# Pool copies ordered one by one, separate index buffers for the two expert gathers, a new decode order on the tensor engine, and separate scratch for the gate sums

A Trainium2 kernel in raw Bass, reviewed for correctness before it was run.

## The reference

~~~python
import jax, jax.numpy as jnp
from jax import lax
import numpy as np
D_MODEL = 1024
BATCH = 1
SEQ = 512
DEPTH = 1
DEC_BATCH = 8
DEC_SEQ = 16
PAST_LEN = 256
CHUNK = 64
Q_BLOCK = 128
EPS = 1e-6
FOX_HEADS = 8
FOX_HEAD_DIM = 64
FOX_WIDTH = FOX_HEADS * FOX_HEAD_DIM
FORGET_BIAS_INIT = 2.0
MLA_HEADS = 8
MLA_NOPE_DIM = 64
MLA_ROPE_DIM = 32
MLA_V_DIM = 64
MLA_Q_LORA = 256
MLA_KV_LORA = 128
MLA_WIDTH = MLA_HEADS * MLA_V_DIM
ROPE_BASE = 10000.0
MIX_WIDTH = FOX_WIDTH + MLA_WIDTH
OFF_FQ = 0
OFF_FK = OFF_FQ + FOX_WIDTH
OFF_FV = OFF_FK + FOX_WIDTH
OFF_FF = OFF_FV + FOX_WIDTH
OFF_CQ = OFF_FF + FOX_HEADS
OFF_CKV = OFF_CQ + MLA_Q_LORA
OFF_KR = OFF_CKV + MLA_KV_LORA
IN_WIDTH = OFF_KR + MLA_ROPE_DIM
PEER_HEADS = 8
PEER_N_KEYS = 128
PEER_EXPERTS = PEER_N_KEYS * PEER_N_KEYS
PEER_KEY_DIM = 256
PEER_HALF = PEER_KEY_DIM // 2
PEER_TOPK = 16
PEER_TOK_BLOCK = 128
kernel_name = "fox_mla_peer_streaming_step"
F32 = jnp.float32
def _rmsnorm(x, g):
    xf = x.astype(F32)
    y = xf * lax.rsqrt(jnp.mean(xf * xf, axis=-1, keepdims=True) + EPS)
    return (y * g.astype(F32)).astype(x.dtype)
def _rope(x, pos):
    half = x.shape[-1] // 2
    inv = ROPE_BASE ** (-jnp.arange(half, dtype=F32) / half)
    ang = pos.astype(F32)[:, None] * inv[None, :]
    shape = (1, pos.shape[0]) + (1,) * (x.ndim - 3) + (half,)
    cos = jnp.cos(ang).reshape(shape)
    sin = jnp.sin(ang).reshape(shape)
    xf = x.astype(F32)
    x1, x2 = xf[..., :half], xf[..., half:]
    return jnp.concatenate([x1 * cos - x2 * sin, x1 * sin + x2 * cos], axis=-1).astype(x.dtype)
def _attend(q, k, v, q_pos, k_pos, c_q, c_k, chunk_causal):
    scale = q.shape[-1] ** -0.5
    s = jnp.einsum('bqhd,bkhd->bhqk', q, k, preferred_element_type=F32) * scale
    if c_q is not None:
        s = s + (jnp.transpose(c_q, (0, 2, 1))[..., :, None]
                 - jnp.transpose(c_k, (0, 2, 1))[..., None, :])
    if chunk_causal:
        mask = (k_pos[None, :] // CHUNK) <= (q_pos[:, None] // CHUNK)
    else:
        mask = k_pos[None, :] <= q_pos[:, None]
    s = jnp.where(mask, s, -jnp.inf)
    p = jax.nn.softmax(s, axis=-1)
    return jnp.einsum('bhqk,bkhd->bqhd', p.astype(v.dtype), v)
def _sweep(q, k, v, pos, c, chunk_causal):
    B, S = q.shape[0], q.shape[1]
    nb = S // Q_BLOCK
    def one(i):
        start = i * Q_BLOCK
        qb = lax.dynamic_slice_in_dim(q, start, Q_BLOCK, 1)
        pb = lax.dynamic_slice_in_dim(pos, start, Q_BLOCK, 0)
        cb = None if c is None else lax.dynamic_slice_in_dim(c, start, Q_BLOCK, 1)
        return _attend(qb, k, v, pb, pos, cb, c, chunk_causal)
    out = lax.map(one, jnp.arange(nb))
    return jnp.moveaxis(out, 0, 1).reshape(B, S, out.shape[-2], out.shape[-1])
def _peer(h, w_pq, sub_keys, peer_u, peer_v):
    T, D = h.shape
    pad = (-T) % PEER_TOK_BLOCK
    blocks = jnp.pad(h, ((0, pad), (0, 0))).reshape(-1, PEER_TOK_BLOCK, D)
    def one(xb):
        q = (xb @ w_pq).reshape(PEER_TOK_BLOCK, PEER_HEADS, PEER_KEY_DIM).astype(F32)
        q = q * lax.rsqrt(jnp.mean(q * q, axis=-1, keepdims=True) + EPS)
        s1 = jnp.einsum('thd,hnd->thn', q[..., :PEER_HALF], sub_keys[0].astype(F32))
        s2 = jnp.einsum('thd,hnd->thn', q[..., PEER_HALF:], sub_keys[1].astype(F32))
        v1, i1 = lax.top_k(s1, PEER_TOPK)
        v2, i2 = lax.top_k(s2, PEER_TOPK)
        cand = (v1[..., :, None] + v2[..., None, :]).reshape(PEER_TOK_BLOCK, PEER_HEADS, PEER_TOPK * PEER_TOPK)
        sv, si = lax.top_k(cand, PEER_TOPK)
        e = (jnp.take_along_axis(i1, si // PEER_TOPK, axis=-1) * PEER_N_KEYS
             + jnp.take_along_axis(i2, si % PEER_TOPK, axis=-1))
        g = jax.nn.softmax(sv, axis=-1).reshape(PEER_TOK_BLOCK, PEER_HEADS * PEER_TOPK)
        e = e.reshape(PEER_TOK_BLOCK, PEER_HEADS * PEER_TOPK)
        a = jnp.einsum('tkd,td->tk', peer_u[e], xb, preferred_element_type=F32)
        act = (jax.nn.gelu(a, approximate=False) * g).astype(peer_v.dtype)
        return jnp.einsum('tk,tkd->td', act, peer_v[e])
    out = lax.map(one, blocks).reshape(-1, D)
    return out[:T]
def _layer(x, pos, past, g_mix, w_in, b_f, g_q, w_uq, g_kv, w_ukv, w_o, g_ffn,
           w_pq, sub_keys, peer_u, peer_v):
    B, S, D = x.shape
    h = _rmsnorm(x, g_mix)
    z = h @ w_in
    fq = z[..., OFF_FQ:OFF_FK].reshape(B, S, FOX_HEADS, FOX_HEAD_DIM)
    fk = z[..., OFF_FK:OFF_FV].reshape(B, S, FOX_HEADS, FOX_HEAD_DIM)
    fv = z[..., OFF_FV:OFF_FF].reshape(B, S, FOX_HEADS, FOX_HEAD_DIM)
    flogf = jax.nn.log_sigmoid(z[..., OFF_FF:OFF_CQ].astype(F32) + b_f.astype(F32))
    cq = _rmsnorm(z[..., OFF_CQ:OFF_CKV], g_q)
    q = (cq @ w_uq).reshape(B, S, MLA_HEADS, MLA_NOPE_DIM + MLA_ROPE_DIM)
    q = jnp.concatenate([q[..., :MLA_NOPE_DIM], _rope(q[..., MLA_NOPE_DIM:], pos)], axis=-1)
    ckv = _rmsnorm(z[..., OFF_CKV:OFF_KR], g_kv)
    krope = _rope(z[..., OFF_KR:IN_WIDTH], pos)
    new_state = (fk, fv, flogf, ckv, krope)
    if past is None:
        fk_all, fv_all, logf_all, ckv_all, kr_all = new_state
        k_pos = pos
    else:
        pk, pv, plf, pckv, pkr = past
        fk_all = jnp.concatenate([pk, fk.astype(pk.dtype)], axis=1)
        fv_all = jnp.concatenate([pv, fv.astype(pv.dtype)], axis=1)
        logf_all = jnp.concatenate([plf.astype(F32), flogf], axis=1)
        ckv_all = jnp.concatenate([pckv, ckv.astype(pckv.dtype)], axis=1)
        kr_all = jnp.concatenate([pkr, krope.astype(pkr.dtype)], axis=1)
        k_pos = jnp.arange(pk.shape[1] + S, dtype=jnp.int32)
    L = fk_all.shape[1]
    c_all = jnp.cumsum(logf_all.astype(F32), axis=1)
    kv = (ckv_all @ w_ukv).reshape(B, L, MLA_HEADS, MLA_NOPE_DIM + MLA_V_DIM)
    mk = jnp.concatenate([kv[..., :MLA_NOPE_DIM],
                          jnp.broadcast_to(kr_all[:, :, None, :], (B, L, MLA_HEADS, MLA_ROPE_DIM)).astype(kv.dtype)],
                         axis=-1)
    mv = kv[..., MLA_NOPE_DIM:]
    if past is None:
        fo = _sweep(fq, fk_all, fv_all, pos, c_all, False)
        mo = _sweep(q, mk, mv, pos, None, True)
    else:
        fo = _attend(fq, fk_all, fv_all, pos, k_pos, c_all[:, L - S:], c_all, False)
        mo = _attend(q, mk, mv, pos, k_pos, None, None, True)
    o = jnp.concatenate([fo.reshape(B, S, FOX_WIDTH), mo.reshape(B, S, MLA_WIDTH).astype(fo.dtype)], axis=-1) @ w_o
    x = x + o
    h2 = _rmsnorm(x, g_ffn)
    x = x + _peer(h2.reshape(B * S, D), w_pq, sub_keys, peer_u, peer_v).reshape(B, S, D)
    return x, new_state
def setup_inputs(seed: int = 0) -> dict:
    key = jax.random.key(seed)
    ks = jax.random.split(key, 24)
    n = jax.random.normal
    D = D_MODEL
    return {
        "x_prompt": n(ks[0], (BATCH, SEQ, D), F32),
        "x_sample": n(ks[1], (DEC_BATCH, DEC_SEQ, D), F32),
        "cache_fox_k": n(ks[2], (DEPTH, DEC_BATCH, PAST_LEN, FOX_HEADS, FOX_HEAD_DIM), F32),
        "cache_fox_v": n(ks[3], (DEPTH, DEC_BATCH, PAST_LEN, FOX_HEADS, FOX_HEAD_DIM), F32),
        "cache_fox_logf": jax.nn.log_sigmoid(FORGET_BIAS_INIT + n(ks[4], (DEPTH, DEC_BATCH, PAST_LEN, FOX_HEADS), F32)),
        "cache_mla_ckv": n(ks[5], (DEPTH, DEC_BATCH, PAST_LEN, MLA_KV_LORA), F32),
        "cache_mla_krope": n(ks[6], (DEPTH, DEC_BATCH, PAST_LEN, MLA_ROPE_DIM), F32),
        "g_mix": 1.0 + 0.02 * n(ks[7], (DEPTH, D), F32),
        "w_in": n(ks[8], (DEPTH, D, IN_WIDTH), F32) * D ** -0.5,
        "b_f": FORGET_BIAS_INIT + 0.1 * n(ks[9], (DEPTH, FOX_HEADS), F32),
        "g_q": 1.0 + 0.02 * n(ks[10], (DEPTH, MLA_Q_LORA), F32),
        "w_uq": n(ks[11], (DEPTH, MLA_Q_LORA, MLA_HEADS * (MLA_NOPE_DIM + MLA_ROPE_DIM)), F32) * MLA_Q_LORA ** -0.5,
        "g_kv": 1.0 + 0.02 * n(ks[12], (DEPTH, MLA_KV_LORA), F32),
        "w_ukv": n(ks[13], (DEPTH, MLA_KV_LORA, MLA_HEADS * (MLA_NOPE_DIM + MLA_V_DIM)), F32) * MLA_KV_LORA ** -0.5,
        "w_o": n(ks[14], (DEPTH, MIX_WIDTH, D), F32) * MIX_WIDTH ** -0.5,
        "g_ffn": 1.0 + 0.02 * n(ks[15], (DEPTH, D), F32),
        "w_pq": n(ks[16], (DEPTH, D, PEER_HEADS * PEER_KEY_DIM), F32) * D ** -0.5,
        "peer_sub_keys": n(ks[17], (DEPTH, 2, PEER_HEADS, PEER_N_KEYS, PEER_HALF), F32) * PEER_HALF ** -0.5,
        "peer_u": n(ks[18], (DEPTH, PEER_EXPERTS, D), F32) * D ** -0.5,
        "peer_v": n(ks[19], (DEPTH, PEER_EXPERTS, D), F32) * PEER_HEADS ** -0.5,
        "g_final": 1.0 + 0.02 * n(ks[20], (D,), F32),
    }
def reference(x_prompt, x_sample, cache_fox_k, cache_fox_v, cache_fox_logf, cache_mla_ckv,
              cache_mla_krope, g_mix, w_in, b_f, g_q, w_uq, g_kv, w_ukv, w_o, g_ffn, w_pq,
              peer_sub_keys, peer_u, peer_v, g_final):
    pos_p = jnp.arange(x_prompt.shape[1], dtype=jnp.int32)
    past_len = cache_fox_k.shape[2]
    pos_s = past_len + jnp.arange(x_sample.shape[1], dtype=jnp.int32)
    yp, ys = x_prompt, x_sample
    st_p, st_s = [], []
    for l in range(DEPTH):
        lw = (g_mix[l], w_in[l], b_f[l], g_q[l], w_uq[l], g_kv[l], w_ukv[l], w_o[l], g_ffn[l],
              w_pq[l], peer_sub_keys[l], peer_u[l], peer_v[l])
        yp, new_p = _layer(yp, pos_p, None, *lw)
        past = (cache_fox_k[l], cache_fox_v[l], cache_fox_logf[l], cache_mla_ckv[l], cache_mla_krope[l])
        ys, new_s = _layer(ys, pos_s, past, *lw)
        st_p.append(new_p)
        st_s.append(new_s)
    y_prompt = _rmsnorm(yp, g_final)
    y_sample = _rmsnorm(ys, g_final)
    p_fox_k = jnp.stack([s[0] for s in st_p])
    p_fox_v = jnp.stack([s[1] for s in st_p])
    p_fox_logf = jnp.stack([s[2] for s in st_p])
    p_mla_ckv = jnp.stack([s[3] for s in st_p])
    p_mla_krope = jnp.stack([s[4] for s in st_p])
    s_fox_k = jnp.stack([s[0] for s in st_s])
    s_fox_v = jnp.stack([s[1] for s in st_s])
    s_fox_logf = jnp.stack([s[2] for s in st_s])
    s_mla_ckv = jnp.stack([s[3] for s in st_s])
    s_mla_krope = jnp.stack([s[4] for s in st_s])
    return (y_prompt, y_sample, p_fox_k, p_fox_v, p_fox_logf, p_mla_ckv, p_mla_krope,
            s_fox_k, s_fox_v, s_fox_logf, s_mla_ckv, s_mla_krope)
_drawn_inputs = setup_inputs
def setup_inputs(seed=0):
    import zlib
    import numpy as np
    out = dict(_drawn_inputs(seed))
    spreads = {}
    factors = {'g_mix': 2.823, 'g_q': 6.605, 'g_kv': 3.053, 'g_final': 8.645, 'g_ffn': 5.769}
    for name, (base, spread) in spreads.items():
        noise = np.random.default_rng([zlib.crc32(name.encode()), seed]).standard_normal(out[name].shape)
        drawn = base * np.exp(spread * noise) if base else spread * noise
        out[name] = __import__('jax').numpy.asarray(drawn.astype(out[name].dtype))
    for name, factor in factors.items():
        out[name] = (out[name] * factor).astype(out[name].dtype)
    return out
~~~

## The kernel before

This version failed with a data race:

~~~text
RaceCondition: Serialization hazard (Pool instruction with Q7 core 0 writing SBUF partitions 64-79 then Pool instruction with Q7 core 4 writing SBUF partitions 64-79): the earlier instruction is Pool instruction #12 and engine Pool is only synchronized with Pool instructions through #4 when the current instruction issues; two Q7 cores both reading, or both writing, the same 16 SBUF partitions at the same time can corrupt data and hang the Pool engine (seen on trn2 hardware). Make the Pool engine wait for the earlier instruction's completion before it issues the current one.
Earlier instruction:
I-301 :  PL TensorCopy out=[dt.float32@kmT_87_set+265728:[[4096, 32], [1, 512]]] in=[dt.float32@zT_63_set+164224:[[2560, 32], [512, 4], [1, 128]]]  update:S[kr_copied]++1
Current instruction:
I-302 :  PL Memset out=[dt.float32@qbd_91_set:[[4096, 128], [1, 4096]]] mode=Const constant=0  update:S[pool_chain]++1
~~~

Parts that the change does not touch are left out, as marked.

~~~python
from contextlib import ExitStack
import numpy as np
import concourse.bass as bass
from concourse import mybir
F32 = mybir.dt.float32
BF16 = mybir.dt.bfloat16
U32 = mybir.dt.uint32
ALU = mybir.AluOpType
ACT = mybir.ActivationFunctionType
AX = mybir.AxisListType
P = 128
D = 1024
KD = D // P
SEQ, DB, DS, PAST = 512, 8, 16, 256
TP = SEQ // P
T = TP + 1
NT = T * P
FH, HD = 8, 64
MH, NOPE, ROPE, VD = 8, 64, 32, 64
QL, KVL = 256, 128
L = PAST + DS
R_FF, R_CQ, R_CKV, R_KR = 0, FH, FH + QL, FH + QL + KVL
RW = R_KR + ROPE
FOX_SCALE = float(HD) ** -0.5
MLA_SCALE = float(NOPE + ROPE) ** -0.5
PH, NK, TK = 8, 128, 16
SEL = PH * TK
EPS = 1e-6
NEG = -1e30
XCHG = 4
GI = SEL // (2 * XCHG)
def peer_step_kernel(nc, t_in, t_out):
# ... lines 33 to 42 left out
    with ExitStack() as ctx:
        def sem(name):
            return ctx.enter_context(nc.semaphore(name))
# ... lines 46 to 136 left out
        k1 = Region(g_at)
        sw = k1("sw", [P, PH, 2, NK])
        sr = k1("sr", [P, PH, 2, NK])
        cand = k1("cand", [P, PH, TK, TK])
        candr = k1("candr", [P, PH, TK, TK])
        onehot = k1("onehot", [P, SEL, TK])
        v16 = k1("v16", [P, PH, 2, TK])
        i16 = k1("i16", [P, PH, 2, TK], U32)
        cv = k1("cv", [P, PH, TK])
        ci = k1("ci", [P, PH, TK], U32)
        hi = k1("hi", [P, SEL], U32)
        lo = k1("lo", [P, SEL], U32)
        e1 = k1("e1", [P, SEL])
        e2 = k1("e2", [P, SEL])
        iota = k1("iota", [P, TK])
        g1 = Region(g_at)
        ubuf = g1("ubuf", [P, 2, XCHG, D])
        gscr = g1("gscr", [P, D])
        yout = g1("yout", [P, D])
        ix = g1("ix", [P, 2, XCHG], U32)
        dots = g1("dots", [P, 2, XCHG])
        gelu = g1("gelu", [P, 2, XCHG])
        wts = g1("wts", [P, 2, XCHG])
        assert g1.at <= a_at
        vbuf = Region(v_at)("vbuf", [P, 2, XCHG, D])
        ps = ctx.enter_context(nc.psum_tensor("ps", [P, 8, 512], F32))
        x_loaded, c_loaded, wr_loaded, wk_loaded, wv_loaded, wq_loaded, wu_loaded = (
            sem(n) for n in ("x_loaded", "c_loaded", "wr_loaded", "wk_loaded", "wv_loaded", "wq_loaded", "wu_loaded"))
        squares, meansq, rms_ready, h_ready = (sem(n) for n in ("squares", "meansq", "rms_ready", "h_ready"))
        proj_done, proj_copied = sem("proj_done"), sem("proj_copied")
        ss_ready, rt_ready, ff_abs, ff_log, rows_ready = (
            sem(n) for n in ("ss_ready", "rt_ready", "ff_abs", "ff_log", "rows_ready"))
        state_stored = sem("state_stored")
        tr_done, tr_copied = sem("tr_done"), sem("tr_copied")
        nc_ready, ncs_ready, lfs_loaded = sem("nc_ready"), sem("ncs_ready"), sem("lfs_loaded")
        mq_done, mq_nope, mq_rope = sem("mq_done"), sem("mq_nope"), sem("mq_rope")
        mk_done, mk_copied, kr_copied = sem("mk_done"), sem("mk_copied"), sem("kr_copied")
        qp_done, qs_ready, qbd_ready = sem("qp_done"), sem("qs_ready"), sem("qbd_ready")
        s_done, max_ready, exp_done, p_ready = sem("s_done"), sem("max_ready"), sem("exp_done"), sem("p_ready")
        pt_done, pt_copied, pv_done, o_copied = sem("pt_done"), sem("pt_copied"), sem("pv_done"), sem("o_copied")
        batch_loaded = [sem("batch_loaded0"), sem("batch_loaded1")]
        new_keys = sem("new_keys")
        up_done = sem("up_done")
        wo_loaded, late_loaded, wpq_loaded = sem("wo_loaded"), sem("late_loaded"), [sem("wpq0"), sem("wpq1")]
        out_done, x2_ready, ss2_ready, rt2_ready, h2_ready = (
            sem(n) for n in ("out_done", "x2_ready", "ss2_ready", "rt2_ready", "h2_ready"))
        h2t_done, h2t_copied = sem("h2t_done"), sem("h2t_copied")
        pq_done, pq_copied, sc_done, rt3_ready, rs3_ready, sc_copied = (
            sem(n) for n in ("pq_done", "pq_copied", "sc_done", "rt3_ready", "rs3_ready", "sc_copied"))
        gate_in, gate_exp, topk_done = sem("gate_in"), sem("gate_exp"), sem("topk_done")
        idx_ready, idx_taken = sem("idx_ready"), sem("idx_taken")
        u_loaded = [sem("u_loaded0"), sem("u_loaded1")]
        v_loaded = [sem("v_loaded0"), sem("v_loaded1")]
        dots_done, gelu_done, acc_done = sem("dots_done"), sem("gelu_done"), sem("acc_done")
        ss3_ready, rt4_ready, y_ready, y_stored = (
            sem(n) for n in ("ss3_ready", "rt4_ready", "y_ready", "y_stored"))
        act_chain, dve_chain, dve_loop, pool_chain = (
            sem(n) for n in ("act_chain", "dve_chain", "dve_loop", "pool_chain"))
        tile_in = sem("tile_in")
        wait_carrier = sem("wait_carrier")
        UNITS = 64
        ALL = UNITS + 2 * DB
        def unit(n):
            pair, hh, i = n // 8, n // 4 % 2, n % 4
            return pair // 4, pair % 4, hh, i, (i + 1) * P
        def keys_of(n):
# ... lines 203 to 205 left out
        def _(sp):
            ld = sp.dma_start
            ld(hT[:], t_in["xT"]).then_inc(x_loaded, 16)
            for dst, name in ((ident, "ident"), (ones, "ones"), (gm, "gm"), (c_rope, "c_rope"), (c_rrow, "c_rrow"),
                              (cb, "cb"), (bfb, "bfb"), (gq, "gq"), (gkv, "gkv")):
                ld(dst[:], t_in[name]).then_inc(c_loaded, 16)
            ld(selh[0:FH], t_in["selh"]).then_inc(c_loaded, 16)
            ld(selb[0:DB * FH], t_in["selb"]).then_inc(c_loaded, 16)
            ld(wr[:], t_in["wr"]).then_inc(wr_loaded, 16)
            ld(wk[:], t_in["wk"]).then_inc(wk_loaded, 16)
            for dst, name in ((w_uq, "w_uq"), (w_uk, "w_uk"), (w_uv, "w_uv")):
                ld(dst[:], t_in[name]).then_inc(wu_loaded, 16)
            ld(w_ukT[0:NOPE], t_in["w_ukT"]).then_inc(wu_loaded, 16)
            sp.wait_ge(meansq, 1)
# ... lines 220 to 230 left out
            sp.wait_ge(tr_copied, 10)
            ld(lfs[0:64, 0:PAST], t_in["past_logf"]).then_inc(lfs_loaded, 16)
            new_logf = t_out["logf"][SEQ:NT].rearrange("(b q) h -> b h q", b=DB)
            for b in range(DB):
                ld(lfs[b * FH:(b + 1) * FH, PAST:L], new_logf[b], allow_slow_non_contiguous=True).then_inc(lfs_loaded, 16)
            def load_batch(b):
                s = b % 2
# ... lines 238 to 240 left out
                if b >= 2:
                    sp.wait_ge(pv_done, UNITS + 2 * (b - 2) + 2)
                q = batch_loaded[s]
                new = slice(SEQ + b * DS, SEQ + (b + 1) * DS)
                ld(kTs[:, s, :, 0:PAST], t_in["past_k"][b]).then_inc(q, 16)
                ld(vs[:, s], t_in["past_v"][b].rearrange("(j p) c -> p j c", p=P)).then_inc(q, 16)
                ld(vn[0:DS, s], t_out["fv"][new]).then_inc(q, 16)
                ld(ckTs[:, s, 0:PAST], t_in["past_ckvT"][b]).then_inc(q, 16)
                ld(krTs[64:96, s, 0:PAST], t_in["past_krT"][b]).then_inc(q, 16)
                ld(ckr[:, s], t_in["past_ckv"][b].rearrange("(j p) c -> p j c", p=P)).then_inc(q, 16)
                ld(ckn[0:DS, s], t_out["ckv"][new]).then_inc(q, 16)
            load_batch(0)
            load_batch(1)
            sp.wait_ge(pv_done, UNITS)
            ld(w_o[:], t_in["w_o"]).then_inc(wo_loaded, 16)
            for b in range(2, DB):
# ... lines 257 to 269 left out
            with sp.Fori(0, T) as t:
                sp.wait_ge(y_ready, t + 1)
                ld(t_out["y"][bass.ts(t, P)], yout[:]).then_inc(y_stored, 16)
                sp.wait_ge(y_stored, 16 * t + 16)
                sp.sem_inc(wait_carrier, 1)
        @block.gpsimd
        def _(pool):
            n = [0]
            def link(ins):
                n[0] += 1
                ins.then_inc(pool_chain, 1)
                pool.wait_ge(pool_chain, n[0])
            pool.wait_ge(tr_copied, 5)
            pool.wait_ge(proj_done, 23)
            for h in range(MH):
                nc.gpsimd.tensor_copy(kmT[64:96, h, :].rearrange("p (t k) -> p t k", t=TP),
                                      zT[64:96, 0:TP, 3, :]).then_inc(kr_copied, 1)
            link(nc.gpsimd.memset(qbd[:], 0.0))
            pool.wait_ge(proj_copied, 23)
            for c in range(4):
                for hh in range(2):
                    rows = slice(64 * hh, 64 * hh + 64)
                    nc.gpsimd.tensor_copy(qbd[rows, c, :, 2 * c + hh, :],
                                          fqT[rows, c, SEQ:NT].rearrange("p (b q) -> p b q", b=DB)).then_inc(qbd_ready, 1)
            for b in range(DB):
                s = b % 2
                new = slice(b * DS, (b + 1) * DS)
                if b == 0:
                    pool.wait_ge(state_stored, 16 * 5)
                    pool.wait_ge(qs_ready, 3)
                    pool.wait_ge(mk_copied, 8)
                    pool.wait_ge(tr_copied, 10)
                if b >= 2:
                    pool.wait_ge(pv_done, UNITS + 2 * (b - 2) + 2)
                nc.gpsimd.tensor_copy(kTs[:, s, :, PAST:L], kT[:, :, SEQ + b * DS:SEQ + (b + 1) * DS]).then_inc(new_keys, 1)
                nc.gpsimd.tensor_copy(ckTs[:, s, PAST:L], zT[:, TP, 2, new]).then_inc(new_keys, 1)
                nc.gpsimd.tensor_copy(krTs[64:96, s, PAST:L], zT[64:96, TP, 3, new]).then_inc(new_keys, 1)
            def gather(dst, table, half, s, done):
                nc.gpsimd.indirect_dma_start(
                    out=dst[:, half, s, :], out_offset=None, in_=t_in[table],
                    in_offset=bass.IndirectOffsetOnAxis(ix[:, half, s:s + 1], 0),
                    bounds_check=NK * NK - 1, oob_is_err=True, engine_sem=idx_taken).then_inc(done[half], 16)
            with pool.Fori(0, T) as t:
                with pool.Fori(0, GI) as j:
                    i2 = (t * GI + j) * 2
                    for half in range(2):
                        pool.wait_ge(idx_ready, i2 + half + 1)
                        pool.wait_ge(dots_done, i2 + half + 1)
                        pool.sem_inc(wait_carrier, 1)
                        for s in range(XCHG):
                            gather(ubuf, "peer_u", half, s, u_loaded)
                    for half in range(2):
                        pool.wait_ge(acc_done, i2 + half + 1)
                        pool.sem_inc(wait_carrier, 1)
                        for s in range(XCHG):
                            gather(vbuf, "peer_v", half, s, v_loaded)
        @block.scalar
        def _(act):
            n = [0]
            A = nc.scalar.activation
            def link(ins):
                n[0] += 1
                ins.then_inc(act_chain, 1)
                act.wait_ge(act_chain, n[0])
            act.wait_ge(x_loaded, 16)
            for k in range(KD):
                A(sq[:, k], hT[:, k], ACT.Square).then_inc(squares, 1)
            act.wait_ge(meansq, 1)
            act.wait_ge(dve_chain, 1)
            A(rmsb[:, 0:SEQ], ps[:, 0, :], ACT.Sqrt, scale=1.0 / D, bias=eps_col[:, 0:1]).then_inc(rms_ready, 1)
            A(rmsb[:, SEQ:NT], ps[:, 1, 0:P], ACT.Sqrt, scale=1.0 / D, bias=eps_col[:, 0:1]).then_inc(rms_ready, 1)
            def copy_projection(n):
                act.wait_ge(proj_done, n + 1)
                bank = ps[:, 2 + n % 4]
                if n < 5:
                    A(zr[:, n], bank[:, 0:RW], ACT.Copy).then_inc(proj_copied, 1)
                elif n < 10:
                    A(fk[:, n - 5], bank, ACT.Copy).then_inc(proj_copied, 1)
                elif n < 15:
                    A(fv[:, n - 10], bank, ACT.Copy).then_inc(proj_copied, 1)
                else:
                    c, part = divmod(n - 15, 2)
                    dst = fqT[:, c, SEQ:NT] if part else fqT[:, c, 0:SEQ]
                    A(dst, bank[:, 0:P] if part else bank, ACT.Copy, scale=FOX_SCALE).then_inc(proj_copied, 1)
            for n_ in range(10):
                copy_projection(n_)
# ... lines 356 to 363 left out
            for u in range(10):
                act.wait_ge(tr_done, u + 1)
                bank = ps[:, 6 + u % 2].rearrange("p (c k) -> p c k", c=4)
                if u < 5:
                    A(zT[:, u], bank, ACT.Copy).then_inc(tr_copied, 1)
                else:
                    A(kT[:, :, (u - 5) * P:(u - 4) * P], bank, ACT.Copy).then_inc(tr_copied, 1)
            for h in range(MH):
                b = 3 * (h % 2)
                act.wait_ge(mq_done, h + 1)
                A(qmT[0:NOPE, h, 0:SEQ], ps[0:NOPE, b], ACT.Copy, scale=MLA_SCALE)
                A(qmT[0:NOPE, h, SEQ:NT], ps[0:NOPE, b + 2, 0:P], ACT.Copy, scale=MLA_SCALE).then_inc(mq_nope, 1)
            for u in range(12):
                act.wait_ge(mk_done, u + 1)
                bank = ps[:, u % 4]
                if u < 8:
                    A(kmT[0:NOPE, u], bank[0:NOPE], ACT.Copy).then_inc(mk_copied, 1)
                else:
                    A(vm[:, u - 8], bank, ACT.Copy).then_inc(mk_copied, 1)
            for g in range(2):
                act.wait_ge(qp_done, g + 1)
                if g == 0:
                    act.wait_ge(rows_ready, 1)
                A(qps[:, :, 4 * g:4 * g + 4, :].rearrange("p b h q -> p h b q"),
                  ps[:, 4 + g].rearrange("p (h b q) -> p h b q", h=4, b=DB), ACT.Copy).then_inc(qs_ready, 1)
            act.wait_ge(mq_rope, MH)
            A(qrs[64:96].rearrange("p b h q -> p h b q"),
              qmT[64:96, :, SEQ:NT].rearrange("p h (b q) -> p h b q", b=DB), ACT.Copy).then_inc(qs_ready, 1)
            def exponentials(n):
                nk = keys_of(n)
# ... lines 394 to 398 left out
            def copy_transposed(n):
# ... lines 400 to 403 left out
                if n < UNITS:
                    nk = keys_of(n)
                    A(probT[:, n % 3, 0:nk], bank[:, 0:nk], ACT.Copy).then_inc(pt_copied, 1)
                else:
                    A(probT[:, n % 3, 0:PAST], bank[:, 0:PAST], ACT.Copy)
                    A(probT[0:DS, n % 3, PAST:PAST + P], bank[0:DS, PAST:PAST + P], ACT.Copy).then_inc(pt_copied, 1)
            for n_ in range(ALL + 2):
                if n_ < ALL:
# ... lines 412 to 414 left out
            for t in range(T):
# ... lines 416 to 418 left out
                for g in range(2):
                    act.wait_ge(h2t_done, 2 * t + g + 1)
                    A(h2T[:, 4 * g:4 * g + 4, t * P:(t + 1) * P],
                      ps[:, 4 + g].rearrange("p (c k) -> p c k", c=4), ACT.Copy).then_inc(h2t_copied, 1)
            def copy_queries(h):
                act.wait_ge(pq_done, h + 1)
# ... lines 425 to 433 left out
                    act.wait_ge(rs3_ready, h)
                A(small[:, 50:55], ps[:, 6, 0:T], ACT.Sqrt, scale=1.0 / (2 * P), bias=eps_col[:, 0:1]).then_inc(rt3_ready, 1)
                act.wait_ge(rs3_ready, h + 1)
                for t in range(T):
                    ins = A(sc[:, t, h], ps[:, 3 + t // 2, 256 * (t % 2):256 * (t % 2) + 256], ACT.Copy,
                            scale=small[:, 55 + t:56 + t])
                ins.then_inc(sc_copied, 1)
            copy_queries(0)
            for h in range(PH):
                if h + 1 < PH:
                    copy_queries(h + 1)
                copy_scores(h)
            with act.Fori(0, T) as t:
                act.wait_ge(gate_in, t + 1)
                A(cv[:], cv[:], ACT.Exp).then_inc(gate_exp, 1)
            def take_indices(first, half):
                A(ix[:, half], eidx[:, bass.ds(first, XCHG)], ACT.Copy).then_inc(idx_ready, 1)
            act.wait_ge(topk_done, T)
            take_indices(0, 0)
            take_indices(XCHG, 1)
            with act.Fori(0, T) as t:
                with act.Fori(0, GI) as j:
                    i = t * GI + j
                    for half in range(2):
                        act.wait_ge(dots_done, 2 * i + half + 3)
                        A(gelu[:, half], dots[:, half], ACT.Gelu).then_inc(gelu_done, 1)
                    for half in range(2):
                        act.wait_ge(idx_taken, 4 * XCHG * i + 3 * XCHG + XCHG * half)
                        take_indices((i + 1) * 2 * XCHG + XCHG * half, half)
                act.wait_ge(ss3_ready, t + 1)
                A(small[:, 61:62], small[:, 60:61], ACT.Sqrt, scale=1.0 / D, bias=eps_col[:, 0:1]).then_inc(rt4_ready, 1)
        @block.tensor
        def _(pe):
            mm, tr = nc.tensor.matmul, nc.tensor.transpose
            identb, fmask, mmask, nmask = cb[:, 0:P], cb[:, P:2 * P], cb[:, 2 * P:3 * P], cb[:, 3 * P:3 * P + DS]
            pe.wait_ge(c_loaded, 16 * 11)
            for k in range(KD):
                pe.wait_ge(squares, k + 1)
                mm(ps[:, 0, :], ones[:], sq[:, k, 0:SEQ], start=(k == 0), stop=(k == KD - 1))
                last = mm(ps[:, 1, 0:P], ones[:], sq[:, k, SEQ:NT], start=(k == 0), stop=(k == KD - 1))
            last.then_inc(meansq, 1)
            for n in range(23):
                if n >= 4:
                    pe.wait_ge(proj_copied, n - 3)
# ... lines 478 to 523 left out
            for u in range(12):
                if u >= 4:
                    pe.wait_ge(mk_copied, u - 3)
                if u < 8:
                    mm(ps[0:NOPE, u % 4], w_uk[:, u], zT[:, 0:TP, 2, :], start=True, stop=True).then_inc(mk_done, 1)
                else:
                    mm(ps[:, u % 4], zT[:, u - 8, 2, :], w_uv[:], start=True, stop=True).then_inc(mk_done, 1)
            for h in range(MH):
                last = mm(ps[:, 4 + h // 4, (h % 4) * P:(h % 4 + 1) * P], w_ukT[0:NOPE, h], qmT[0:NOPE, h, SEQ:NT],
# ... lines 533 to 535 left out
            def scores(n):
# ... lines 537 to 542 left out
                if n == 32:
                    pe.wait_ge(kr_copied, MH)
                if n < UNITS:
                    kind, c, hh, i, nk = unit(n)
                    h = 2 * c + hh
                    diag = bank[:, i * P:(i + 1) * P]
                    if kind == 0:
                        rows = slice(64 * hh, 64 * hh + 64)
                        mm(bank[:, 0:nk], fqT[rows, c, i * P:(i + 1) * P], kT[rows, c, 0:nk], start=True, stop=False)
                        mm(bank[:, 0:nk], selh[0:FH, h], ncT[0:FH, 0:nk], start=False, stop=False)
                        mm(diag, identb, fmask, start=False, stop=True).then_inc(s_done, 1)
                    else:
                        mm(bank[:, 0:nk], qmT[0:96, h, i * P:(i + 1) * P], kmT[0:96, h, 0:nk], start=True, stop=False)
                        mm(diag, identb, mmask, start=False, stop=True).then_inc(s_done, 1)
                    return
                b, kind = divmod(n - UNITS, 2)
                s = b % 2
                if kind == 0:
                    pe.wait_ge(batch_loaded[s], 16 * 7 * (b // 2 + 1))
                    pe.wait_ge(new_keys, 3 * (b + 1))
                    if b == 0:
                        pe.wait_ge(qbd_ready, 8)
                        pe.wait_ge(ncs_ready, 1)
                        pe.wait_ge(qs_ready, 3)
                    for c in range(4):
                        mm(bank[:, 0:L], qbd[:, c, b].rearrange("p h q -> p (h q)"), kTs[:, s, c], start=(c == 0), stop=False)
                    mm(bank[:, 0:L], selb[0:64, b], ncS[0:64], start=False, stop=False)
                    mm(bank[:, PAST:L], identb, nmask, start=False, stop=True).then_inc(s_done, 1)
                else:
                    mm(bank[:, 0:L], qps[:, b].rearrange("p h q -> p (h q)"), ckTs[:, s], start=True, stop=False)
                    mm(bank[:, 0:L], qrs[64:96, b].rearrange("p h q -> p (h q)"), krTs[64:96, s],
                       start=False, stop=True).then_inc(s_done, 1)
            def transpose_probabilities(n):
                pe.wait_ge(p_ready, n + 1)
# ... lines 577 to 582 left out
                last.then_inc(pt_done, 1)
            def values(n):
                pe.wait_ge(pt_copied, n + 1)
                pT = probT[:, n % 3]
# ... lines 587 to 600 left out
                s = b % 2
                pe.wait_ge(o_copied, 8 + m - 1)
                bank = ps[:, 5 + m % 2]
                for c in range(4 if kind == 0 else 1):
                    for k in range(3):
                        rows = slice(0, P if k < 2 else DS)
                        on = dict(start=(k == 0), stop=(k == 2))
                        if kind == 0:
                            v = vs[:, s, k, c * P:(c + 1) * P] if k < 2 else vn[0:DS, s, c * P:(c + 1) * P]
                            last = mm(bank[:, 32 * c:32 * c + 32], v, pT[rows, k * P + 32 * c:k * P + 32 * c + 32], **on)
                        else:
                            v = ckr[:, s, k] if k < 2 else ckn[0:DS, s]
                            last = mm(bank[:, 0:P], v, pT[rows, k * P:(k + 1) * P], **on)
                last.then_inc(pv_done, 1)
            for n in range(ALL + 3):
                if n < ALL:
                    scores(n)
                if 2 <= n < ALL + 2:
                    transpose_probabilities(n - 2)
                if n >= 3:
                    values(n - 3)
            pe.wait_ge(o_copied, 8 + 2 * DB)
            for h in range(MH):
                last = mm(ps[64 * (h % 2):64 * (h % 2) + 64, 7, (h // 2) * P:(h // 2 + 1) * P],
                          w_uv[:, h * VD:(h + 1) * VD], latT[:, h], start=True, stop=True)
            last.then_inc(up_done, 1)
            def project_out(t):
                if t == 0:
                    pe.wait_ge(wo_loaded, 16)
                    pe.wait_ge(o_copied, 8 + 2 * DB + 1)
                if t >= 2:
                    pe.wait_ge(x2_ready, t - 1)
                for j in range(2):
                    for c in range(8):
                        last = mm(ps[:, 2 * (t % 2) + j], oT[:, c, t * P:(t + 1) * P], w_o[:, c, j * 512:(j + 1) * 512],
# ... lines 636 to 687 left out
        def _(dve):
            V = nc.vector
# ... lines 690 to 699 left out
            for k in range(KD):
                V.scalar_tensor_tensor(out=hT[:, k], in0=hT[:, k], scalar=gm[:, k:k + 1], in1=rstdb[:],
                                       op0=ALU.mult, op1=ALU.mult).then_inc(h_ready, 1)
            dve.wait_ge(proj_copied, 5)
            for t in range(T):
# ... lines 705 to 729 left out
            V.scalar_tensor_tensor(out=krl[:, :, 0:FH], in0=x_ff, scalar=0.0, in1=krl[:, :, 16:24],
                                   op0=ALU.min, op1=ALU.subtract).then_inc(rows_ready, 1)
            dve.wait_ge(tr_copied, 5)
            dve.wait_ge(proj_done, 23)
# ... lines 734 to 738 left out
            for h in range(MH):
# ... lines 740 to 746 left out
                V.tensor_tensor(qmT[rr, h, 0:SEQ], t1, t2, ALU.add)
                V.tensor_tensor(qmT[rr, h, SEQ:NT], probT[rr, 0, 0:P], probT[rr, 1, 0:P], ALU.add).then_inc(mq_rope, 1)
                dve.wait_ge(mq_rope, h + 1)
            dve.wait_ge(lfs_loaded, 16 * (1 + DB))
            link(V.tensor_scalar(lfs[0:64], lfs[0:64], -1.0, None, ALU.mult))
            V.tensor_tensor_scan(ncS[0:64], prob[0:64, 1, 0:L], lfs[0:64], 0.0, ALU.mult, ALU.add).then_inc(ncs_ready, 1)
            dve.wait_ge(ncs_ready, 1)
            def row_max(n):
                dve.wait_ge(s_done, n + 1)
                V.tensor_reduce(small[:, 32 + n % 4:33 + n % 4], ps[:, n % 3, 0:keys_of(n)], AX.X, ALU.max,
                                negate=True).then_inc(max_ready, 1)
            def normalise(n):
                dve.wait_ge(exp_done, n + 1)
                q = small[:, 36 + n % 4:37 + n % 4]
                link(V.reciprocal(q, q))
                pr = prob[:, n % 4, 0:keys_of(n)]
                V.tensor_scalar(pr, pr, q, None, ALU.mult).then_inc(p_ready, 1)
            def copy_out(n):
                dve.wait_ge(pv_done, n + 1)
# ... lines 766 to 778 left out
                else:
                    if b == 0:
                        dve.wait_ge(wo_loaded, 16)
                    V.tensor_copy(latT[:, :, b * DS:(b + 1) * DS], bank.rearrange("p (h q) -> p h q", h=MH)).then_inc(o_copied, 1)
            for n_ in range(ALL + 4):
                if n_ < ALL:
# ... lines 785 to 792 left out
            for t in range(T):
                dve.wait_ge(out_done, t + 1)
                V.tensor_tensor(x2[:, t], x2[:, t], ps[:, 2 * (t % 2):2 * (t % 2) + 2].rearrange("p a b -> p (a b)"),
                                ALU.add).then_inc(x2_ready, 1)
                dve.wait_ge(x2_ready, t + 1)
                V.tensor_tensor_reduce(out=h2[:, t], in0=x2[:, t], in1=x2[:, t], scale=1.0, scalar=0.0, op0=ALU.mult,
                                       op1=ALU.add, accum_out=small[:, 40 + t:41 + t]).then_inc(ss2_ready, 1)
                dve.wait_ge(rt2_ready, t + 1)
                link(V.reciprocal(small[:, 45 + t:46 + t], small[:, 45 + t:46 + t]))
                V.scalar_tensor_tensor(out=h2[:, t], in0=x2[:, t], scalar=small[:, 45 + t:46 + t], in1=gffn[:],
                                       op0=ALU.mult, op1=ALU.mult).then_inc(h2_ready, 1)
            for h in range(PH):
                dve.wait_ge(rt3_ready, h + 1)
                if h >= 1:
                    dve.wait_ge(sc_copied, h)
                V.reciprocal(small[:, 55:60], small[:, 50:55]).then_inc(rs3_ready, 1)
            dve.wait_ge(sc_copied, PH)
            dve.wait_ge(h2_ready, T)
# ... lines 811 to 813 left out
            LINKS = 13
            with dve.Fori(0, T) as t:
                q = [0]
                def step(ins):
                    q[0] += 1
                    ins.then_inc(dve_loop, 1)
                    dve.wait_ge(dve_loop, t * LINKS + q[0])
                    dve.sem_inc(wait_carrier, 1)
                step(V.tensor_copy(sw[:].rearrange("p h c k -> p (h c k)"),
                                   sc[:].rearrange("p t h k -> p t (h k)")[:, bass.ds(t, 1), :].rearrange("p a k -> p (a k)")))
                def top16(src, rest, val, idx):
                    for s, v in zip(src, val):
                        ins = V.max(v[:, 0:8], s)
# ... lines 827 to 834 left out
                    for r_, v, i_ in zip(rest, val, idx):
                        ins = V.max_index(i_[:, 8:16], v[:, 8:16], r_)
                    step(ins)
                both = [(h, c) for h in range(PH) for c in range(2)]
                top16([sw[:, h, c] for h, c in both], [sr[:, h, c] for h, c in both],
                      [v16[:, h, c] for h, c in both], [i16[:, h, c] for h, c in both])
                a = v16[:, :, 0, :].unsqueeze(3).broadcast_to([P, PH, TK, TK])
                b_ = v16[:, :, 1, :].unsqueeze(2).broadcast_to([P, PH, TK, TK])
                step(V.tensor_tensor(cand[:], a, b_, ALU.add))
                flat = lambda x, h: x[:, h].rearrange("p a b -> p (a b)")
                top16([flat(cand, h) for h in range(PH)], [flat(candr, h) for h in range(PH)],
                      [cv[:, h] for h in range(PH)], [ci[:, h] for h in range(PH)])
                cflat = ci[:].rearrange("p h k -> p (h k)")
                V.tensor_scalar(hi[:], cflat, 4, None, ALU.logical_shift_right)
                V.tensor_scalar(lo[:], cflat, TK - 1, None, ALU.bitwise_and)
                V.tensor_copy(e1[:, 0:PH].unsqueeze(2), cv[:, :, 0:1])
                step(V.tensor_copy(e2[:, 0:PH].unsqueeze(2), cv[:, :, 0:1]))
                V.tensor_tensor(cv[:], cv[:], e2[:, 0:PH].unsqueeze(2).broadcast_to([P, PH, TK]), ALU.subtract).then_inc(gate_in, 1)
                for pos, c, e in ((hi, 0, e1), (lo, 1, e2)):
                    for h in range(PH):
                        pass
                    V.tensor_tensor(onehot[:], pos[:].unsqueeze(2).broadcast_to([P, SEL, TK]),
                                    iota[:].unsqueeze(1).broadcast_to([P, SEL, TK]), ALU.is_equal).then_inc(tile_in, 1)
                    dve.wait_ge(tile_in, t * 6 + 3 * c + 1)
                    V.tensor_tensor(onehot[:].rearrange("p (h k) j -> p h k j", h=PH), onehot[:].rearrange("p (h k) j -> p h k j", h=PH),
                                    i16[:, :, c, :].unsqueeze(2).broadcast_to([P, PH, TK, TK]), ALU.mult).then_inc(tile_in, 1)
                    dve.wait_ge(tile_in, t * 6 + 3 * c + 2)
                    V.tensor_reduce(e[:], onehot[:], AX.X, ALU.add).then_inc(tile_in, 1)
                    dve.wait_ge(tile_in, t * 6 + 3 * c + 3)
                V.scalar_tensor_tensor(out=eidx[:, bass.ds(t * SEL, SEL)], in0=e1[:], scalar=float(NK), in1=e2[:],
                                       op0=ALU.mult, op1=ALU.add)
                dve.wait_ge(gate_exp, t + 1)
                step(V.tensor_reduce(e1[:, 0:PH], cv[:], AX.X, ALU.add))
                step(V.reciprocal(e2[:, 0:PH], e1[:, 0:PH]))
                V.tensor_tensor(gate[:, bass.ds(t * SEL, SEL)].rearrange("p (h k) -> p h k", h=PH), cv[:],
                                e2[:, 0:PH].unsqueeze(2).broadcast_to([P, PH, TK]), ALU.mult).then_inc(topk_done, 1)
                assert q[0] == LINKS, q[0]
            V.memset(eidx[:, NT:NT + 2 * XCHG].bitcast(F32), 0.0)
            dve.wait_ge(topk_done, T)
            V.memset(gscr[:, 0:8], 0.0).then_inc(dots_done, 2)
            V.memset(gscr[:, 0:8], 0.0).then_inc(acc_done, 2)
            y_link = sem("y_link")
            XL = 2 * (XCHG + 1) - 2
            with dve.Fori(0, T) as t:
                row = lambda x: x[:, bass.ds(t, 1), :].rearrange("p a k -> p (a k)")
                with dve.Fori(0, GI) as j:
                    i = t * GI + j
                    for half in range(2):
                        dve.wait_ge(u_loaded[half], 16 * XCHG * i + 16 * XCHG)
                        for s in range(XCHG):
                            ins = V.scalar_tensor_tensor(out=ubuf[:, half, s], in0=ubuf[:, half, s], scalar=1.0, in1=row(h2),
                                                         op0=ALU.mult, op1=ALU.mult, accum_out=dots[:, half, s:s + 1])
                        ins.then_inc(dots_done, 1)
                    q = 0
                    for half in range(2):
                        dve.wait_ge(gelu_done, 2 * i + half + 1)
                        V.tensor_tensor(wts[:, half], gelu[:, half], gate[:, bass.ds(i * 2 * XCHG + XCHG * half, XCHG)],
                                        ALU.mult).then_inc(y_link, 1)
                        q += 1
                        dve.wait_ge(y_link, i * XL + q)
                        dve.wait_ge(v_loaded[half], 16 * XCHG * i + 16 * XCHG)
                        for s in range(XCHG):
                            ins = V.scalar_tensor_tensor(out=row(x2), in0=vbuf[:, half, s], scalar=wts[:, half, s:s + 1],
                                                         in1=row(x2), op0=ALU.mult, op1=ALU.add)
                            if s < XCHG - 1:
                                q += 1
                                ins.then_inc(y_link, 1)
                                dve.wait_ge(y_link, i * XL + q)
                        ins.then_inc(acc_done, 1)
                        dve.wait_ge(acc_done, 2 * i + half + 3)
                    assert q == XL
                dve.wait_ge(y_stored, t * 16)
                V.scalar_tensor_tensor(out=gscr[:], in0=row(x2), scalar=1.0, in1=row(x2), op0=ALU.mult, op1=ALU.mult,
                                       accum_out=small[:, 60:61]).then_inc(ss3_ready, 1)
                dve.wait_ge(rt4_ready, t + 1)
                V.reciprocal(small[:, 62:63], small[:, 61:62]).then_inc(tile_in, 1)
                dve.wait_ge(tile_in, T * 6 + t + 1)
                V.scalar_tensor_tensor(out=yout[:], in0=row(x2), scalar=small[:, 62:63], in1=gfin[:],
                                       op0=ALU.mult, op1=ALU.mult).then_inc(y_ready, 1)
def _rope_tables():
    half = ROPE // 2
    inv = (np.float32(10000.0) ** (-np.arange(half, dtype=np.float32) / np.float32(half))).astype(np.float32)
    pos = np.concatenate([np.arange(SEQ), np.tile(PAST + np.arange(DS), DB)]).astype(np.float32)
# ... lines 918 to 971 left out
_OUTS = {"y": (NT, D), "fk": (NT, FH * HD), "fv": (NT, FH * HD), "logf": (NT, FH), "ckv": (NT, KVL), "krope": (NT, ROPE)}
def kernel(**inputs):
# ... lines 974 to 977 left out
    for name, a in _arrays(inputs).items():
        a = np.ascontiguousarray(a)
        arrays[f"in_{name}"] = a
        t_in[name] = nc.dram_tensor(f"in_{name}", a.shape, mybir.dt.from_np(a.dtype), kind="ExternalInput").ap()
    for name, shape in _OUTS.items():
        t_out[name] = nc.dram_tensor(f"out_{name}", shape, F32, kind="ExternalOutput").ap()
# ... lines 984 to 992 left out
~~~

## The change

The change makes every GpSimd copy wait for its own completion, so no two Pool instructions on different cores overlap in the same partitions. It gives the `peer_u` and `peer_v` gathers their own index tiles, `ixu` and `ixv`, each refilled once the rows it fetched have arrived, so the next `u` gather can start early. In the decode part the tensor engine finishes the values of an older unit before it asks for the next batch's scores. The softmax sums of the expert gate move out of `e1` and `e2` into `gsum`.

~~~diff
--- before.py
+++ after.py
@@ -148,13 +148,15 @@
         lo = k1("lo", [P, SEL], U32)
         e1 = k1("e1", [P, SEL])
         e2 = k1("e2", [P, SEL])
         iota = k1("iota", [P, TK])
+        gsum = k1("gsum", [P, 3, PH])
         g1 = Region(g_at)
         ubuf = g1("ubuf", [P, 2, XCHG, D])
         gscr = g1("gscr", [P, D])
         yout = g1("yout", [P, D])
-        ix = g1("ix", [P, 2, XCHG], U32)
+        ixu = g1("ixu", [P, 2, XCHG], U32)
+        ixv = g1("ixv", [P, 2, XCHG], U32)
         dots = g1("dots", [P, 2, XCHG])
         gelu = g1("gelu", [P, 2, XCHG])
         wts = g1("wts", [P, 2, XCHG])
         assert g1.at <= a_at
@@ -183,9 +185,9 @@
         h2t_done, h2t_copied = sem("h2t_done"), sem("h2t_copied")
         pq_done, pq_copied, sc_done, rt3_ready, rs3_ready, sc_copied = (
             sem(n) for n in ("pq_done", "pq_copied", "sc_done", "rt3_ready", "rs3_ready", "sc_copied"))
         gate_in, gate_exp, topk_done = sem("gate_in"), sem("gate_exp"), sem("topk_done")
-        idx_ready, idx_taken = sem("idx_ready"), sem("idx_taken")
+        ixu_ready, ixv_ready = sem("ixu_ready"), sem("ixv_ready")
         u_loaded = [sem("u_loaded0"), sem("u_loaded1")]
         v_loaded = [sem("v_loaded0"), sem("v_loaded1")]
         dots_done, gelu_done, acc_done = sem("dots_done"), sem("gelu_done"), sem("acc_done")
         ss3_ready, rt4_ready, y_ready, y_stored = (
@@ -283,15 +285,17 @@
             pool.wait_ge(proj_done, 23)
             for h in range(MH):
                 nc.gpsimd.tensor_copy(kmT[64:96, h, :].rearrange("p (t k) -> p t k", t=TP),
                                       zT[64:96, 0:TP, 3, :]).then_inc(kr_copied, 1)
+                pool.wait_ge(kr_copied, h + 1)
             link(nc.gpsimd.memset(qbd[:], 0.0))
             pool.wait_ge(proj_copied, 23)
             for c in range(4):
                 for hh in range(2):
                     rows = slice(64 * hh, 64 * hh + 64)
                     nc.gpsimd.tensor_copy(qbd[rows, c, :, 2 * c + hh, :],
                                           fqT[rows, c, SEQ:NT].rearrange("p (b q) -> p b q", b=DB)).then_inc(qbd_ready, 1)
+                    pool.wait_ge(qbd_ready, 2 * c + hh + 1)
             for b in range(DB):
                 s = b % 2
                 new = slice(b * DS, (b + 1) * DS)
                 if b == 0:
@@ -300,30 +304,33 @@
                     pool.wait_ge(mk_copied, 8)
                     pool.wait_ge(tr_copied, 10)
                 if b >= 2:
                     pool.wait_ge(pv_done, UNITS + 2 * (b - 2) + 2)
-                nc.gpsimd.tensor_copy(kTs[:, s, :, PAST:L], kT[:, :, SEQ + b * DS:SEQ + (b + 1) * DS]).then_inc(new_keys, 1)
-                nc.gpsimd.tensor_copy(ckTs[:, s, PAST:L], zT[:, TP, 2, new]).then_inc(new_keys, 1)
-                nc.gpsimd.tensor_copy(krTs[64:96, s, PAST:L], zT[64:96, TP, 3, new]).then_inc(new_keys, 1)
-            def gather(dst, table, half, s, done):
+                for i, (dst, src) in enumerate(((kTs[:, s, :, PAST:L], kT[:, :, SEQ + b * DS:SEQ + (b + 1) * DS]),
+                                                (ckTs[:, s, PAST:L], zT[:, TP, 2, new]),
+                                                (krTs[64:96, s, PAST:L], zT[64:96, TP, 3, new]))):
+                    nc.gpsimd.tensor_copy(dst, src).then_inc(new_keys, 1)
+                    pool.wait_ge(new_keys, 3 * b + i + 1)
+            def gather(dst, table, ix, half, s, done):
                 nc.gpsimd.indirect_dma_start(
                     out=dst[:, half, s, :], out_offset=None, in_=t_in[table],
                     in_offset=bass.IndirectOffsetOnAxis(ix[:, half, s:s + 1], 0),
-                    bounds_check=NK * NK - 1, oob_is_err=True, engine_sem=idx_taken).then_inc(done[half], 16)
+                    bounds_check=NK * NK - 1, oob_is_err=True).then_inc(done[half], 16)
             with pool.Fori(0, T) as t:
                 with pool.Fori(0, GI) as j:
                     i2 = (t * GI + j) * 2
                     for half in range(2):
-                        pool.wait_ge(idx_ready, i2 + half + 1)
+                        pool.wait_ge(ixu_ready, i2 + half + 1)
                         pool.wait_ge(dots_done, i2 + half + 1)
                         pool.sem_inc(wait_carrier, 1)
                         for s in range(XCHG):
-                            gather(ubuf, "peer_u", half, s, u_loaded)
+                            gather(ubuf, "peer_u", ixu, half, s, u_loaded)
                     for half in range(2):
+                        pool.wait_ge(ixv_ready, i2 + half + 1)
                         pool.wait_ge(acc_done, i2 + half + 1)
                         pool.sem_inc(wait_carrier, 1)
                         for s in range(XCHG):
-                            gather(vbuf, "peer_v", half, s, v_loaded)
+                            gather(vbuf, "peer_v", ixv, half, s, v_loaded)
         @block.scalar
         def _(act):
             n = [0]
             A = nc.scalar.activation
@@ -445,22 +452,24 @@
                 copy_scores(h)
             with act.Fori(0, T) as t:
                 act.wait_ge(gate_in, t + 1)
                 A(cv[:], cv[:], ACT.Exp).then_inc(gate_exp, 1)
-            def take_indices(first, half):
-                A(ix[:, half], eidx[:, bass.ds(first, XCHG)], ACT.Copy).then_inc(idx_ready, 1)
+            def take_indices(ix, ready, first, half):
+                A(ix[:, half], eidx[:, bass.ds(first, XCHG)], ACT.Copy).then_inc(ready, 1)
             act.wait_ge(topk_done, T)
-            take_indices(0, 0)
-            take_indices(XCHG, 1)
+            for half in range(2):
+                take_indices(ixu, ixu_ready, half * XCHG, half)
+                take_indices(ixv, ixv_ready, half * XCHG, half)
             with act.Fori(0, T) as t:
                 with act.Fori(0, GI) as j:
                     i = t * GI + j
                     for half in range(2):
                         act.wait_ge(dots_done, 2 * i + half + 3)
                         A(gelu[:, half], dots[:, half], ACT.Gelu).then_inc(gelu_done, 1)
+                        take_indices(ixu, ixu_ready, (i + 1) * 2 * XCHG + XCHG * half, half)
                     for half in range(2):
-                        act.wait_ge(idx_taken, 4 * XCHG * i + 3 * XCHG + XCHG * half)
-                        take_indices((i + 1) * 2 * XCHG + XCHG * half, half)
+                        act.wait_ge(v_loaded[half], 16 * XCHG * i + 16 * XCHG)
+                        take_indices(ixv, ixv_ready, (i + 1) * 2 * XCHG + XCHG * half, half)
                 act.wait_ge(ss3_ready, t + 1)
                 A(small[:, 61:62], small[:, 60:61], ACT.Sqrt, scale=1.0 / D, bias=eps_col[:, 0:1]).then_inc(rt4_ready, 1)
         @block.tensor
         def _(pe):
@@ -612,13 +621,15 @@
                             v = ckr[:, s, k] if k < 2 else ckn[0:DS, s]
                             last = mm(bank[:, 0:P], v, pT[rows, k * P:(k + 1) * P], **on)
                 last.then_inc(pv_done, 1)
             for n in range(ALL + 3):
+                if n >= UNITS + 3:
+                    values(n - 3)
                 if n < ALL:
                     scores(n)
                 if 2 <= n < ALL + 2:
                     transpose_probabilities(n - 2)
-                if n >= 3:
+                if 3 <= n < UNITS + 3:
                     values(n - 3)
             pe.wait_ge(o_copied, 8 + 2 * DB)
             for h in range(MH):
                 last = mm(ps[64 * (h % 2):64 * (h % 2) + 64, 7, (h // 2) * P:(h // 2 + 1) * P],
@@ -846,14 +857,11 @@
                       [cv[:, h] for h in range(PH)], [ci[:, h] for h in range(PH)])
                 cflat = ci[:].rearrange("p h k -> p (h k)")
                 V.tensor_scalar(hi[:], cflat, 4, None, ALU.logical_shift_right)
                 V.tensor_scalar(lo[:], cflat, TK - 1, None, ALU.bitwise_and)
-                V.tensor_copy(e1[:, 0:PH].unsqueeze(2), cv[:, :, 0:1])
-                step(V.tensor_copy(e2[:, 0:PH].unsqueeze(2), cv[:, :, 0:1]))
-                V.tensor_tensor(cv[:], cv[:], e2[:, 0:PH].unsqueeze(2).broadcast_to([P, PH, TK]), ALU.subtract).then_inc(gate_in, 1)
+                step(V.tensor_copy(gsum[:, 2].unsqueeze(2), cv[:, :, 0:1]))
+                V.tensor_tensor(cv[:], cv[:], gsum[:, 2].unsqueeze(2).broadcast_to([P, PH, TK]), ALU.subtract).then_inc(gate_in, 1)
                 for pos, c, e in ((hi, 0, e1), (lo, 1, e2)):
-                    for h in range(PH):
-                        pass
                     V.tensor_tensor(onehot[:], pos[:].unsqueeze(2).broadcast_to([P, SEL, TK]),
                                     iota[:].unsqueeze(1).broadcast_to([P, SEL, TK]), ALU.is_equal).then_inc(tile_in, 1)
                     dve.wait_ge(tile_in, t * 6 + 3 * c + 1)
                     V.tensor_tensor(onehot[:].rearrange("p (h k) j -> p h k j", h=PH), onehot[:].rearrange("p (h k) j -> p h k j", h=PH),
@@ -863,17 +871,20 @@
                     dve.wait_ge(tile_in, t * 6 + 3 * c + 3)
                 V.scalar_tensor_tensor(out=eidx[:, bass.ds(t * SEL, SEL)], in0=e1[:], scalar=float(NK), in1=e2[:],
                                        op0=ALU.mult, op1=ALU.add)
                 dve.wait_ge(gate_exp, t + 1)
-                step(V.tensor_reduce(e1[:, 0:PH], cv[:], AX.X, ALU.add))
-                step(V.reciprocal(e2[:, 0:PH], e1[:, 0:PH]))
+                step(V.tensor_reduce(gsum[:, 0], cv[:], AX.X, ALU.add))
+                step(V.reciprocal(gsum[:, 1], gsum[:, 0]))
                 V.tensor_tensor(gate[:, bass.ds(t * SEL, SEL)].rearrange("p (h k) -> p h k", h=PH), cv[:],
-                                e2[:, 0:PH].unsqueeze(2).broadcast_to([P, PH, TK]), ALU.mult).then_inc(topk_done, 1)
+                                gsum[:, 1].unsqueeze(2).broadcast_to([P, PH, TK]), ALU.mult).then_inc(topk_done, 1)
+                dve.wait_ge(topk_done, t + 1)
+                dve.sem_inc(wait_carrier, 1)
                 assert q[0] == LINKS, q[0]
             V.memset(eidx[:, NT:NT + 2 * XCHG].bitcast(F32), 0.0)
             dve.wait_ge(topk_done, T)
             V.memset(gscr[:, 0:8], 0.0).then_inc(dots_done, 2)
-            V.memset(gscr[:, 0:8], 0.0).then_inc(acc_done, 2)
+            V.memset(gscr[:, 8:16], 0.0).then_inc(acc_done, 2)
+            dve.wait_ge(acc_done, 2)
             y_link = sem("y_link")
             XL = 2 * (XCHG + 1) - 2
             with dve.Fori(0, T) as t:
                 row = lambda x: x[:, bass.ds(t, 1), :].rearrange("p a k -> p (a k)")
~~~

## The check

The check is the build for the chip, then a run in the instruction-level simulator with its race detector on. The run must end, and the outputs must be finite and agree with the reference within bounds. The ways it can end:

A. it passes
B. a data race: two accesses to the same memory (SBUF, PSUM or DRAM) that nothing orders, a PSUM bank conflict among them
C. a semaphore race: a wait that different increments can meet, or an increment or clear that is not ordered with a wait and can change what the wait sees
D. deadlock or hang: instructions wait on each other for ever, whether the build finds the cycle, the simulator stops, or the run times out
E. NaN or inf turns up in an output or on the way
F. wrong values: finite, but they differ from the reference by more than the check allows
G. a read of memory that was never written or still holds another tile's data, or an access out of bounds
H. the build refuses the kernel: no space, an operand or instruction that the hardware rules do not allow, or a check of the builder such as low-precision accumulation
I. the chip stops the program with an error

## The review, before the run

**Pool hazard.** The old failure was the last `kmT` copy against the `qbd` memset.
- Now `pool.wait_ge(kr_copied, h + 1)` follows each of the 8 copies.
- `link` closes the memset, `qbd_ready` is awaited at 1..8, and `new_keys` at `3 * b + i + 1`, which is 1..24.
- Only Pool raises these three semaphores. PE's waits of `MH`, 8 and `3 * (b + 1)` still match.
- The Trainium skill's GPSIMD reference asks for such a wait where a Pool instruction reads partitions that a different core wrote in the preceding one, and the printed message asks for it between two writes through different cores. Safe.

**Decode order on PE.** Batch b overwrites slot `b % 2` after `pv_done` reaches UNITS+2(b-2)+2, so `values(UNITS+2b-3)` must finish first.
- `scores(UNITS+2b)` needs that batch. In the old order it came before that `values` call within one iteration, a cycle.
- Now iteration n=UNITS+2b runs `values(n-3)` first.
- That call needs `pt_copied` UNITS+2b-2, from a transpose issued in iteration n-1. ACT reaches the copy after `exponentials(n-1)`, whose scores are already issued.
- Output banks 5 and 6: `o_copied` ≥ 8+m-1 means unit m-2 is out. DVE gets there without `scores(n)`.
- The tail still runs to `values(ALL-1)`. No unit is skipped or doubled at n=UNITS+3.

**Index tiles.** `ixu_ready` and `ixv_ready` each start at 2 and reach 2i+half+3 in trip i. Pool in trip i+1 waits for 2(i+1)+half+1, the same number.
- `ixu[:, half]` is rewritten after `dots_done` 2i+half+3. DVE gives that only after `u_loaded[half]` 64i+64, so all four gathers have landed.
- `ixv[:, half]` is rewritten after `v_loaded[half]` 64i+64.
- The next increments of `v_loaded[half]` need both `ixv_ready` (ACT has passed its wait) and `acc_done` (DVE has passed). Neither wait can be met by a later trip.
- Dropping `engine_sem` relies on DMA completion covering the index read. The descriptors are built from those indices, so that holds.

**Gather loop liveness.** Pool issues u0, u1, v0, v1. ACT does gelu and `ixu` for both halves, then waits for v0 and v1. DVE needs u, then gelu, then v. No step waits on a later one. The `ss3_ready`/`rt4_ready` exchange comes after ACT's last refill of the token tile.

**Padding.** At i=79 the refill reads `eidx[640:648]`, which DVE zeroes before it raises `dots_done`.

**Top-k loop.** Steps per trip are still 13, taking four per `top16`: 1+4+1+4+1+1+1.
- `gsum` rows 0, 1 and 2 are separate, and each dependent use follows a `step`.
- `e1` and `e2` are no longer overwritten behind the `eidx` read.
- `tile_in` rises 6 per trip, and the last loop waits at T*6+t+1.
- The new `topk_done` wait of t+1 is met by the instruction before it.

**Scratch.** The `gscr` memsets now touch disjoint columns, and `dve.wait_ge(acc_done, 2)` closes both before `gscr` is reused.

**Overlay.** `ubuf` takes 32 KiB, `gscr` and `yout` 8 KiB, so `ixu` begins at 40 KiB, over `v16`. ACT writes it only after `topk_done` T, and the gathers wait on `dots_done`. `iota` and `gsum` lie past 45 KiB, outside `g1`.

**Numerics.** The gate still subtracts the top score before `Exp`. Indices below 16384 pass exactly through ACT's fp32.

**Least trust.** `k1` ends about 45 KiB + 160 bytes after `g_at`, but the visible assert bounds only `g1`, at about 40 KiB + 160. If `a_at` lies between them, top-k scratch runs over its neighbour; the change adds 96 bytes. Also, the failed run stopped before the `qbd` memset, so that run never exercised decode or the expert stage, and some of their waits are in lines not shown.

A 48%, B 22%, C 5%, D 7%, E 2%, F 8%, G 3%, H 4%, I 1%

Forecast: A.

## The result

The version passed the check.

## Why

**Pool order.** This is the one place two runs decide. The earlier run stopped at the `qbd` memset: the copy before it writes `kmT` at offset 265728 = 64·4096 + 7·512, so it is h = 7, the last of eight. The tool put Q7 core 0 on partitions 64-79 for that copy and core 4 for the memset. Now `pool.wait_ge(kr_copied, h + 1)` stands after each copy, so the eighth is complete before the memset issues. The same shape recurs with `qbd_ready` at 1..8 and `new_keys` at `3 * b + i + 1`, where two copies of 128 partitions and one of 32 follow one another in each batch. Leaving out the wait between the `ckTs` and `krTs` copies would bring the pattern back (not run).

**Decode order.** In the older code, `scores(n)` came before `values(n - 3)` in an iteration. At n = 68, batch 2, `scores(68)` waits for `batch_loaded[0]`. SP starts that load after `pv_done` reaches 66, but values up to unit 64 give only 65. The missing increment comes from `values(65)`, later in PE's own code, so PE would wait for itself. The older version hit the race first, so this stall is a count, not a run. Now `if n >= UNITS + 3:` runs `values(65)` first. The split skips nothing: n = 66 runs unit 63 after its scores, n = 67 runs unit 64 before.

**Index tiles.** ACT refills `ixu[:, half]` after `dots_done` 2i + half + 3. DVE raises that after waiting for `u_loaded[half]` 64(i + 1), four gathers of 16 each. ACT refills `ixv[:, half]` after its own wait on `v_loaded[half]`. That semaphore has two waiters, ACT and DVE, and Pool's next gathers wait for both: `ixv_ready` from ACT and `acc_done` from DVE. With the `ixv_ready` wait left out, a fast DVE could let Pool read an index tile ACT had not refilled (not run).

**Refill counts.** Both ready counts start at 2. Trip i raises them to 2i + half + 3, the number Pool waits for in trip i + 1. The last refill, i = 79, reads `eidx` from 640 to 647, which `V.memset(eidx[:, NT:NT + 2 * XCHG].bitcast(F32), 0.0)` fills.

**Gate scratch.** In the older code the sum into `e1` came after the `eidx` instruction, which reads `e1` and `e2` and carries no increment, with no wait on it in between. `gsum` keeps the sums apart. The build's `assert q[0] == LINKS, q[0]` fixes thirteen steps per trip, and the pass shows it held.

**Scratch space.** `k1` ends 45 KiB + 160 bytes past `g_at`, `g1` at 40 KiB + 160. Only `g1` is asserted against `a_at` in the lines shown. The pass shows no harmful overlap.

**Not settled.** The edits were run together, so no run says which of the later ones were needed. The older version never reached decode or the expert loop. The left-out ACT and DVE lines that schedule `exponentials` and `normalise` are covered only by the pass.

## On a chip

A simulator pass is no proof of a run on hardware. In the expert gate the `Sqrt` results also scale the scores that go through `Exp`; the Trainium skill's page "ScalarE: Activation LUTs" measures up to 165 ULP for exp and 58 for sqrt, over inputs in [1, 2). Pool's order rests on waits in the code, but nothing shown ran this kernel on a chip.

## The review in hindsight

The forecast was right. The step that went furthest past the known failure was the decode count: "`scores(UNITS+2b)` needs that batch. In the old order it came before that `values` call within one iteration, a cycle." The review tested the reordering as a liveness repair, checked the seam at n = UNITS + 3, and then checked that the added second waiter on `v_loaded` cannot be passed by a later trip.

One sentence was looser than its evidence. The review said that `dve.wait_ge(acc_done, 2)` "closes both" memsets. The wait names only the second one; for the first it leans on VectorE's in-order completion, which was not stated. The two memsets touch disjoint columns, and `gscr` is next written only after the first token tile's sixteen trips, so nothing follows from it.

The place given least trust, the unasserted end of `k1`, could not be settled from the shown code and did no visible harm. The 22% on a data race named no pair of accesses beyond that possible overlap.

## What to carry to other kernels

After a Pool race is repaired, look for every other place where Pool instructions follow one another over the same partitions with different partition ranges; the Trainium skill's "GPSIMD Engine Reference" says program order does not hold the cores back. When a load into a reused slot waits for a consumer's count, work out that count at the first reuse and check that the raising instruction stands before the waiting one in the same engine's code. When a semaphore gains a second waiter, check that none of its next increments can change what either wait sees; here they depend on both waiters having passed. An early failure says nothing about the phases it never reached.
